# A change to a kernel

A Trainium2 kernel in Tile. Each change is traced through the code before it is run; then its result is given, and at the end why.

## The inputs

From the reference program:

~~~python
D_MODEL = 1024
BATCH = 1
SEQ = 512
DEPTH = 1
HGRN_HEADS = 8
HGRN_DK = 128
HGRN_DV = D_MODEL // HGRN_HEADS
HGRN_KEY_WIDTH = HGRN_HEADS * HGRN_DK
HGRN_WIDTH = HGRN_HEADS * HGRN_DV
HGRN_CHUNK = 64
HYENA_WIDTH = D_MODEL
HYENA_SHORT = 3
HYENA_BANDS = 16
HYENA_EMB = 1 + 2 * HYENA_BANDS
HYENA_FILTER_HIDDEN = 64
HYENA_MIN_DECAY = -math.log(1e-2) / 1.5
HYENA_MAX_DECAY = -math.log(1e-2) / 0.3
PEER_HEADS = 8
PEER_NKEYS = 128
PEER_EXPERTS = PEER_NKEYS * PEER_NKEYS
PEER_QDIM = 256
PEER_TOPK = 16
PEER_TOKEN_BLOCK = 128
N_BRANCHES = 2
IN_SPLITS = (HGRN_KEY_WIDTH, 2 * HGRN_KEY_WIDTH, 3 * HGRN_KEY_WIDTH,
             3 * HGRN_KEY_WIDTH + HGRN_WIDTH, 3 * HGRN_KEY_WIDTH + 2 * HGRN_WIDTH,
             3 * HGRN_KEY_WIDTH + 2 * HGRN_WIDTH + 3 * HYENA_WIDTH)
IN_COLS = 3 * HGRN_KEY_WIDTH + 2 * HGRN_WIDTH + 3 * HYENA_WIDTH + N_BRANCHES * D_MODEL
RMS_EPS = 1e-6
kernel_name = "hgrn2_hyena_peer_hybrid_block"
~~~

The reference program's inputs, by name, type and shape:

~~~text
x: float32 [1, 512, 1024]
norm_mix_g: float32 [1, 1024]
w_in: float32 [1, 1024, 10240]
hgrn_lb_logits: float32 [2, 1024]
hgrn_norm_g: float32 [1, 128]
hyena_conv_w: float32 [1, 3, 3072]
hyena_conv_b: float32 [1, 3072]
filt_w1: float32 [1, 33, 64]
filt_b1: float32 [1, 64]
filt_freq1: float32 [1, 64]
filt_w2: float32 [1, 64, 64]
filt_b2: float32 [1, 64]
filt_freq2: float32 [1, 64]
filt_w3: float32 [1, 64, 2048]
filt_decay: float32 [1, 2048]
hyena_bias: float32 [1, 1024]
w_branch_a: float32 [1, 1024, 1024]
w_branch_b: float32 [1, 1024, 1024]
w_out: float32 [1, 1024, 1024]
norm_ffn_g: float32 [1, 1024]
peer_w_q: float32 [1, 1024, 2048]
peer_subkeys: float32 [1, 8, 2, 128, 128]
peer_u: float32 [1, 16384, 1024]
peer_v: float32 [1, 16384, 1024]
norm_final_g: float32 [1024]
~~~

## The kernel

This version passes the check below. Parts that the changes do not touch are left out, as marked.

~~~python
import math
from contextlib import ExitStack
from itertools import chain, islice
import numpy as np
import concourse.bass as bass
import concourse.tile as tile
from concourse import mybir
F32 = mybir.dt.float32
F32R = mybir.dt.float32r
I32 = mybir.dt.int32
U32 = mybir.dt.uint32
U8 = mybir.dt.uint8
BF16 = mybir.dt.bfloat16
AF = mybir.ActivationFunctionType
ALU = mybir.AluOpType
AX = mybir.AxisListType
PSUM = bass.MemoryType.PSUM
DRAM = bass.MemoryType.DRAM
P = 128
L = 512
D = 1024
KB = D // P
TB = L // P
HEADS = 8
NK = 128
TOPK = 16
EPS = 1e-6
LEVELS = (128, 64, 32, 16, 8, 4, 2)
PAIRS = [(a, b) for a in range(TOPK) for b in range(TOPK) if (a + 1) * (b + 1) <= TOPK]
NPAIR = len(PAIRS)
NEG = -3.0e38
VEC = {}
# ... lines 33 to 38 left out
NVEC = _o
_c2 = (np.array([2 * math.pi - 6.28125], np.float32).view(np.uint32) & np.uint32(0xFFFFF000)).view(np.float32)[0]
TWO_PI = (6.28125, float(_c2), float(2 * math.pi - 6.28125 - float(_c2)))
PI_IN = float(np.float32(3.1415925))
class Ctx:
    pass
def weave(main, fill, per):
    spent = 0.0
    for c in main:
        spent += c or 0.0
        while spent >= per:
            spent -= per
            next(fill, None)
    for _ in fill:
        pass
def mixed(main, fill, n):
    for i, c in enumerate(main):
        yield c
        if i % n == n - 1:
            yield next(fill, 0.0)
    yield from fill
def advance(gen, cost):
    while cost > 0:
        cost -= next(gen, cost)
def run(gen):
    for _ in gen:
        pass
def split(nc, hi, lo, src, eng=None):
    nc.scalar.copy(hi, src)
    return (eng or nc.vector).tensor_sub(lo, src, hi).ins
def mm3(nc, out, terms, stop=True, late=0):
    n = len(terms)
    for i, ((ah, al), (bh, bl)) in enumerate(terms):
        nc.tensor.matmul(out, ah, bh, start=(i == 0), stop=False)
        nc.tensor.matmul(out, *((al, bh) if late else (ah, bl)), start=False, stop=False)
    for i, ((ah, al), (bh, bl)) in enumerate(terms):
        nc.tensor.matmul(out, *((ah, bl) if late else (al, bh)), start=False, stop=(stop and i == n - 1))
def vcol(C, name, i=0, n=1):
    o, w = VEC[name]
    return C.vec[:, o + i : o + i + n]
def log_table(C, after=None):
    if after is None:
        return C.nc.scalar.preload_act_table_set("natural_log_exp_and_others").ins
    with C.tc.issue_after(after):
        return C.nc.scalar.preload_act_table_set("natural_log_exp_and_others").ins
def rstd_from(C, out, ms, scale):
    C.nc.scalar.activation(out, ms, AF.Ln, scale=scale, bias=C.eps)
    C.nc.scalar.activation(out, out, AF.Exp, scale=-0.5)
def fetch_w(C, src):
    raw = C.wraw.tile([P, KB, P], F32, name="wraw")
    C.nc.sync.dma_start(raw, src)
    return raw
def load_w(C, src, raw=None, eng=None):
    nc = C.nc
    if raw is None:
        raw = fetch_w(C, src)
    hi = C.whi.tile([P, KB, P], F32R, name="whi")
    lo = C.whi.tile([P, KB, P], F32R, name="wlo")
    split(nc, hi, lo, raw, eng)
    return hi, lo
def proj(C, src, xh, xl, eng=None):
    hi, lo = load_w(C, src, eng=eng)
    ps = C.ps_mm.tile([P, L], F32, name="ps_mm")
    mm3(C.nc, ps, [((hi[:, k], lo[:, k]), (xh[:, k], xl[:, k])) for k in range(KB)])
    return ps
def proj_halves(C, srcs, xh, xl, between=None, raws=(None, None)):
    made = []
    for src, raw in zip(srcs, raws):
        hi, lo = load_w(C, src, raw)
        made.append((hi, lo, C.ps_mm.tile([P, L], F32, name="ps_mm")))
    for half in range(2):
        ts_ = slice(half * L // 2, (half + 1) * L // 2)
        for hi, lo, ps in made:
            mm3(C.nc, ps[:, ts_], [((hi[:, k], lo[:, k]), (xh[:, k, ts_], xl[:, k, ts_])) for k in range(KB)])
        if half == 0 and between:
            between()
    return [ps for _, _, ps in made]
def block_kernel(tc, a):
    nc = tc.nc
    with ExitStack() as ctx:
        const = ctx.enter_context(tc.tile_pool(name="const", bufs=1))
        ident = const.tile([P, P], F32, name="ident")
        ones = const.tile([P, P], F32, name="ones")
        nc.vector.memset(ones, 1.0)
        vec = const.tile([P, NVEC], F32, name="vec")
        nc.scalar.dma_start(ident, a["ident"])
        epsc = const.tile([P, 1], F32, name="epsc")
        nc.vector.memset(epsc, EPS)
        C = Ctx()
        C.fetch_vec = lambda: nc.scalar.dma_start(vec, a["vec"])
        C.nc, C.tc, C.a, C.ident, C.ones, C.vec, C.eps = nc, tc, a, ident, ones, vec, epsc
        C.outer = ctx
        dp = ctx.enter_context(tc.tile_pool(name="dram", bufs=1, space=DRAM))
        C.Gd = dp.tile([12, P, P * 32], F32, name="Gd")
        C.hd = dp.tile([L, D], F32, name="hd")
        C.kept = dp.tile([KEPT, P, 2, ND], F32, name="kept")
# ... lines 135 to 137 left out
def turn(C, xn, xh, xl, tb):
    nc = C.nc
    ts_ = slice(tb * P, tb * P + P)
    for half in range(2):
        pt = C.ps_x.tile([P, 512], F32, name="ps_x")
        for j in range(4):
            k = half * 4 + j
            nc.tensor.transpose(pt[:, j * P : j * P + P], xn[:, k * P : k * P + P], C.ident)
        ks = slice(half * 4, half * 4 + 4)
        src = pt.rearrange("p (j t) -> p j t", j=4)
        C.turned = nc.scalar.copy(xh[:, ks, ts_], src).ins
        nc.vector.tensor_sub(xl[:, ks, ts_], src, xh[:, ks, ts_])
FIRST_CONV = (8, 16)
def mixer(C):
    nc, tc, a = C.nc, C.tc, C.a
    wctx = C.wctx = ExitStack()
    C.wraw = wctx.enter_context(tc.tile_pool(name="wraw", bufs=3))
    C.whi = wctx.enter_context(tc.tile_pool(name="whi", bufs=2))
    C.ps_mm = wctx.enter_context(tc.tile_pool(name="ps_mm", bufs=3, space=PSUM))
    C.xctx = ExitStack()
    C.ps_x = C.xctx.enter_context(tc.tile_pool(name="ps_x", bufs=5, space=PSUM))
    xctx = ExitStack()
    xp = xctx.enter_context(tc.tile_pool(name="xp", bufs=1))
    xh = xp.tile([P, KB, L], F32R, name="xh")
    xl = xp.tile([P, KB, L], F32R, name="xl")
    with tc.tile_pool(name="norm", bufs=1) as n1, tc.tile_pool(name="norm2", bufs=TB) as n2:
        log_table(C)
        C.fetch_vec()
        gm = n1.tile([1, D], F32, name="gm")
        gps = [C.ps_x.tile([P, 512], F32, name="ps_x") for _ in range(2)]
        xns, raws = [], []
        for tb in range(TB):
            xn = n2.tile([P, D], F32, name="xn")
            nc.sync.dma_start(xn, a["x"][tb * P : tb * P + P])
            xns.append(xn)
            if tb == 0:
                nc.scalar.dma_start(gm, a["g_mix"])
                for c, pg in enumerate(gps):
                    nc.tensor.matmul(pg, C.ones[0:1], gm[:, c * 512 : c * 512 + 512], start=True, stop=True)
            elif tb < 3:
                raws.append(fetch_w(C, a["w_in"][40 + FIRST_CONV[tb - 1]]))
        for tb, xn in enumerate(xns):
            rs = token_rstd(C, n2, xn, "nrs")
            for c, pg in enumerate(gps):
                xc = xn[:, c * 512 : c * 512 + 512]
                nc.vector.scalar_tensor_tensor(xc, xc, rs, pg, op0=ALU.mult, op1=ALU.mult)
            turn(C, xn, xh, xl, tb)
    rctx = ExitStack()
    branch = rctx.enter_context(tc.tile_pool(name="branch", bufs=1, side="right"))
    C.yb = mg = branch.tile([P, KB, L], F32, name="yb")
    gctx = ExitStack()
    gbp = gctx.enter_context(tc.tile_pool(name="gates_b", bufs=1, side="right"))
    gts = [gbp.tile([P, L], F32, name=f"gt{db}") for db in range(4)]
    def gates_b():
        for db in range(KB):
            ps = proj(C, a["w_in"][72 + db], xh, xl)
            nc.scalar.activation(gts[db], ps, AF.Sigmoid)
            yield
    fill = gates_b()
    with ExitStack() as c2:
        hyena(C, c2, xh, xl, raws, fill)
    with tc.tile_pool(name="gb", bufs=1) as cp:
        gts += [cp.tile([P, L], F32, name=f"gt{db}") for db in range(4, KB)]
        next(fill)
        yh = cp.tile([P, KB, L], F32R, name="yh")
        yl = cp.tile([P, KB, L], F32R, name="yl")
# ... lines 204 to 210 left out
    ap = rctx.enter_context(tc.tile_pool(name="branch_a", bufs=1, side="right"))
    ya = ap.tile([P, KB, L], F32, name="ya")
    ga = ap.tile([P, KB, L], F32, name="ga")
    with ExitStack() as c2:
        rest = hgrn(C, c2, xh, xl, ya, ga)
    with tc.tile_pool(name="yah", bufs=1, side="right") as yp:
        yh = yp.tile([P, KB, L], F32R, name="yah")
        yl = yp.tile([P, KB, L], F32R, name="yal")
        for k in range(KB):
            split(nc, yh[:, k], yl[:, k], ya[:, k])
        run(rest)
        log_table(C, nc.scalar.activation(ga, ga, AF.Sigmoid).ins)
        xctx.close()
        C.woctx = ExitStack()
        wo = C.wo = C.woctx.enter_context(tc.tile_pool(name="wo", bufs=1))
        mh = wo.tile([P, KB, L], F32R, name="mgh")
        ml = wo.tile([P, KB, L], F32R, name="mgl")
        C.wos = []
        w2 = C.woctx.enter_context(tc.tile_pool(name="gwa", bufs=2))
        for db in range(KB):
            ps = proj(C, a["w_a"][db], yh, yl)
            t = w2.tile([P, L], F32, name="gt")
# ... lines 233 to 239 left out
def load_wo(C, pool, c):
    nc = C.nc
    if c % 2 == 0:
        C.wos.append((pool.tile([P, KB, 2 * P], F32R, name=f"woh{c}"), pool.tile([P, KB, 2 * P], F32R, name=f"wol{c}")))
    hi, lo = C.wos[c // 2]
    o = (c % 2) * P
    raw = C.wraw.tile([P, KB, P], F32, name="wraw")
    nc.sync.dma_start(raw, C.a["w_o"][c])
    split(nc, hi[:, :, o : o + P], lo[:, :, o : o + P], raw)
def reverse(ap):
    step, n = ap.ap[1]
    return bass.AP(ap.tensor, ap.offset + step * (n - 1), [ap.ap[0], [-step, n]])
def hyena(C, ctx, xh, xl, raws, fill):
    nc, tc, a = C.nc, C.tc, C.a
    cp = ctx.enter_context(tc.tile_pool(name="hyc", bufs=1))
    w2 = ctx.enter_context(tc.tile_pool(name="hyw", bufs=2))
    HC = 256
    FH = 64
    NJ = HC // P
    H = L // 2
    LOW = 32
    def one_row(name):
        t = cp.tile([P, HC], F32R, name=name)
        nc.vector.memset(t.bitcast(F32), 0.0)
        return t
    def split_row(t, src):
        nc.scalar.copy(t[0:1], src)
        nc.vector.tensor_sub(t[LOW : LOW + 1], src, t[0:1])
    first = dict(zip(FIRST_CONV, proj_halves(C, (None, None), xh, xl, raws=raws)))
    def conv(dst, blk):
        ps = first.pop(blk, None) or proj(C, a["w_in"][40 + blk], xh, xl)
        nc.scalar.activation(dst, ps, AF.Identity, scale=vcol(C, "cw1", blk), bias=vcol(C, "cb", blk))
        nc.vector.scalar_tensor_tensor(dst[:, 1:], ps[:, : L - 1], vcol(C, "cw0", blk), dst[:, 1:], op0=ALU.mult, op1=ALU.add)
        nc.vector.scalar_tensor_tensor(dst[:, : L - 1], ps[:, 1:], vcol(C, "cw2", blk), dst[:, : L - 1], op0=ALU.mult, op1=ALU.add)
    dft = {}
    hid2 = cp.tile([2 * FH, L], F32R, name="hid2")
    alt = cp.tile([P, H + 2], F32R, name="alt")
    altc = cp.tile([P, 1], F32R, name="altc")
    def setup(once):
        for name, w in (("ce", H + 2), ("so", H), ("co", H), ("se", H), ("coT", H), ("soT", H + 2)):
            hi = cp.tile([P, 2, w], F32R, name=name + "h")
            lo = cp.tile([P, 2, w], F32R, name=name + "l")
            for t in range(2):
                raw = once.tile([P, L], F32, name="dftraw", tag="ow", bufs=3)[:, :w]
# ... lines 284 to 286 left out
        raw = once.tile([P, L], F32, name="dftraw", tag="ow", bufs=3)
# ... lines 288 to 293 left out
        zT = w2.tile([P, L], F32, name="zT", tag="x1")[:33]
        nc.sync.dma_start(zT, a["zT"])
        fw1 = once.tile([33, FH], F32, name="fw1")
        nc.sync.dma_start(fw1, a["f_w1"])
        fw2 = once.tile([FH, FH], F32, name="fw2")
        nc.sync.dma_start(fw2, a["f_w2"])
        def sine_layer(dst, ps, b, q):
            arg = once.tile([P, L], F32, name="arg", tag="ow", bufs=3)[:FH]
            kf = once.tile([P, L], F32, name="kf", tag="ow", bufs=3)[:FH]
            nc.vector.tensor_scalar(arg, ps, vcol(C, b)[:FH], vcol(C, q)[:FH], op0=ALU.add, op1=ALU.mult)
            MAGIC = 1.5 * 2.0**23
            nc.vector.tensor_scalar(kf, arg, 1.0 / (2 * math.pi), MAGIC, op0=ALU.mult, op1=ALU.add)
            nc.vector.tensor_scalar(kf, kf, -MAGIC, None, op0=ALU.add)
            for c in TWO_PI:
                nc.vector.scalar_tensor_tensor(arg, kf, -c, arg, op0=ALU.mult, op1=ALU.add)
            nc.vector.tensor_scalar(arg, arg, PI_IN, -PI_IN, op0=ALU.min, op1=ALU.max)
            nc.scalar.activation(dst, arg, AF.Sin)
        hid1 = w2.tile([P, L], F32, name="hid1", tag="vv")[:FH]
        ps = C.ps_x.tile([P, L], F32, name="ps_x")
        nc.tensor.matmul(ps[:FH], fw1, zT, start=True, stop=True)
        sine_layer(hid1, ps[:FH], "f_b1", "f_q1")
        ps = C.ps_x.tile([P, L], F32, name="ps_x")
        nc.tensor.matmul(ps[:FH], fw2, hid1, start=True, stop=True)
        hid = w2.tile([P, L], F32, name="hid", tag="vv")[:FH]
# ... lines 318 to 320 left out
    def ft(dst, mat, fb, src, mid=None):
        mh, ml = dft[mat]
        sl = slice(fb * P, fb * P + P)
        mm3(nc, dst, [((mh[:, t, sl], ml[:, t, sl]), (src[0][:, t], src[1][:, t])) for t in range(2)], stop=mid is None, late=1)
        if mid is not None:
            nc.tensor.matmul(dst, alt[:, sl], mid, start=False, stop=True)
    def nyquist(dst, src, mid):
        for t in range(2):
            nc.tensor.matmul(dst, altc, src[0][:, t], start=(t == 0), stop=False)
            nc.tensor.matmul(dst, altc, src[1][:, t], start=False, stop=False)
        nc.tensor.matmul(dst, alt[:, 0:1], mid, start=False, stop=True)
    def psum(w=HC):
        return C.ps_x.tile([P, L], F32, name="ps_x")[:, :w]
    def hl(pool, shape, name, **kw):
        tag = kw.pop("tag", name)
        return (pool.tile(shape, F32R, name=name + "h", tag=tag + "h", **kw),
                pool.tile(shape, F32R, name=name + "l", tag=tag + "l", **kw))
    um, YN = one_row("um"), one_row("YN")
    mid = [one_row(f"fm{q}") for q in range(2)]
    for half in range(D // HC):
        x0 = cp.tile([P, NJ, L], F32, name="x0")
        u = cp.tile([P, NJ, L], F32, name="u")
        us = hl(cp, [P, 2, HC], "us")
        ud = hl(cp, [P, 2, HC], "ud")
        for j in range(NJ):
            cb = half * NJ + j
            x1 = w2.tile([P, L], F32, name="x1")
            vv = w2.tile([P, L], F32, name="vv")
# ... lines 349 to 352 left out
            sd = w2.tile([P, 2, H], F32, name="sd", bufs=1)
# ... lines 354 to 361 left out
            js = slice(j * P, j * P + P)
            for q, dst in enumerate((us, ud)):
                split(nc, dst[0][:, :, js], dst[1][:, :, js], pt[:, q * HC : q * HC + HC].rearrange("p (t c) -> p t c", t=2))
            pm = psum(P)
# ... lines 366 to 368 left out
        if half == 0:
            with tc.tile_pool(name="hyo", bufs=1, side="right") as once:
                setup(once)
        fw3 = w2.tile([2 * FH, 2, HC], F32, name="fw3", bufs=1)
# ... lines 373 to 375 left out
        fw3h = w2.tile([2 * FH, 2, HC], F32R, name="fw3h", bufs=1)
        fw3l = w2.tile([2 * FH, 2, HC], F32R, name="fw3l", bufs=1)
# ... lines 378 to 380 left out
        decb = w2.tile([P, 2, HC], F32, name="decb", bufs=1)
        with tc.issue_after(C.turned):
            for dr in range(2):
                o = dr * D + half * HC
                nc.scalar.dma_start(decb[:, dr], a["f_decay"][:, o : o + HC].to_broadcast([P, HC]))
            nc.scalar.activation(decb, decb, AF.Abs)
        pm_ = w2.tile([P, 2, 4, HC], F32, name="pm", bufs=1)
        for t in range(TB):
            win = w2.tile([P, 2, HC], F32, name="win")
# ... lines 390 to 402 left out
        for q in range(2):
            fh, fl = hl(cp, [P, 4, HC], f"f{q}")
            for o, op in ((0, ALU.add), (2, ALU.subtract)):
                t_ = w2.tile([P, 2, HC], F32, name="fold", tag="win")
                nc.vector.tensor_tensor(t_, pm_[:, q, 0:2], pm_[:, q, 2:4], op=op)
                split(nc, fh[:, o : o + 2], fl[:, o : o + 2], t_)
                fold.append((fh[:, o : o + 2], fl[:, o : o + 2]))
        ps_, pd_, ms_, md_ = fold
        kA, kB = [], []
        for fb in range(4):
            odd, b = fb // 2, fb % 2
            ps = psum()
            ft(ps, "co" if odd else "ce", b, pd_ if odd else ps_, None if odd else mid[0])
            k_ = cp.tile([P, HC], F32, name=f"kA{fb}")
            if fb == 0:
                nc.scalar.activation(k_, ps, AF.Identity, scale=vcol(C, "kscale"))
            else:
                nc.scalar.mul(k_, ps, 2.0 / 1024)
            kA.append(k_)
            ps = psum()
            ft(ps, "so" if odd else "se", b, ms_ if odd else md_, mid[1] if odd else None)
            k_ = cp.tile([P, HC], F32, name=f"kB{fb}")
            nc.scalar.mul(k_, ps, 2.0 / 1024)
            kB.append(k_)
        kN = w2.tile([1, HC], F32, name="kN", bufs=1)
        ps = psum()
# ... lines 429 to 432 left out
        for fb in range(4):
            odd, b = fb // 2, fb % 2
            ru = psum()
            ft(ru, "co" if odd else "ce", b, ud if odd else us, None if odd else um)
            su = psum()
            ft(su, "so" if odd else "se", b, us if odd else ud, um if odd else None)
            t1 = w2.tile([P, HC], F32, name="t1")
            t2 = w2.tile([P, HC], F32, name="t2")
# ... lines 441 to 444 left out
            t3 = w2.tile([P, HC], F32, name="t3", tag="t1")
            t4 = w2.tile([P, HC], F32, name="t4", tag="t2")
# ... lines 447 to 453 left out
        yn = w2.tile([1, HC], F32, name="yn", bufs=1)
        nc.vector.tensor_mul(yn, un[:1], kN)
        split_row(YN, yn)
        for j in range(NJ):
# ... lines 458 to 461 left out
            for b in range(2):
                for Y, fb, mat in ((Yr, b, "ce"), (Yi, 2 + b, "soT")):
                    terms.append(((Y[0][:, fb, cs], Y[1][:, fb, cs]), (dft[mat][0][:, b], dft[mat][1][:, b])))
            mm3(nc, pe, terms, stop=False)
            nc.tensor.matmul(pe, YN[:, cs], alt, start=False, stop=True)
            po = psum(H)
            terms = []
            for b in range(2):
                for Y, fb, mat in ((Yr, 2 + b, "coT"), (Yi, b, "se")):
                    terms.append(((Y[0][:, fb, cs], Y[1][:, fb, cs]), (dft[mat][0][:, b], dft[mat][1][:, b])))
            mm3(nc, po, terms)
            y = w2.tile([P, L], F32, name="yconv")
            ya_ = w2.tile([P, H], F32, name="yodd")
# ... lines 475 to 480 left out
def hgrn(C, ctx, xh, xl, ya, ga):
    nc, tc, a = C.nc, C.tc, C.a
    cp = ctx.enter_context(tc.tile_pool(name="hgc", bufs=1))
    lb = cp.tile([P, HEADS], F32, name="lb")
    omlb = cp.tile([P, HEADS], F32, name="omlb")
    lbs = cp.tile([P, HEADS], F32, name="lbs")
    mx = cp.tile([P, HEADS], F32, name="lbmx")
    e0 = cp.tile([P, 2, HEADS], F32, name="lbe")
# ... lines 489 to 497 left out
    masks = cp.tile([P, len(LEVELS), P], U8, name="masks")
    with tc.tile_pool(name="mskf", bufs=1) as mp:
        mf = mp.tile([P, len(LEVELS), P], F32, name="mf")
        nc.scalar.dma_start(mf, a["masks"])
        nc.vector.tensor_copy(masks, mf)
    smask = cp.tile([P, L], F32, name="smask")
    nc.scalar.dma_start(smask, a["smask"])
    w1 = ctx.enter_context(tc.tile_pool(name="hgw1", bufs=1))
    w2 = ctx.enter_context(tc.tile_pool(name="hgw", bufs=2))
    def ap(t, off, dims):
        base = t[:]
        return bass.AP(base.tensor, base.offset + off, [base.ap[0]] + dims)
    st = {}
    def project(hd):
        raw = w2.tile([P, 4, L], F32, name="raw")
        for j, blk in enumerate((8 + hd, 16 + hd, hd, 32 + hd)):
            ps = proj(C, a["w_in"][blk], xh, xl)
            nc.scalar.copy(raw[:, j], ps)
            yield
        st[hd] = [raw]
    def values(hd):
        ps = proj(C, a["w_in"][24 + hd], xh, xl)
        vT = w1.tile([P, L], F32, name="vT")
        nc.scalar.copy(vT, ps)
        st[hd].append(vT)
    def transposed(hd):
        vT = st[hd].pop()
        pt = C.ps_x.tile([P, L], F32, name="ps_x")
        for t in range(TB):
            nc.tensor.transpose(pt[:, t * P : t * P + P], vT[:, t * P : t * P + P], C.ident)
        vh = w2.tile([P, TB, P], F32, name="vh")
        nc.scalar.copy(vh, pt.rearrange("p (t c) -> p t c", t=TB))
        st[hd].insert(1, vh)
    def gates():
        for db in range(KB):
            ps = proj(C, a["w_in"][64 + db], xh, xl)
            nc.scalar.copy(ga[:, db], ps)
            yield
    def sigmoids(hd):
        raw = st[hd][0]
        KQ = w2.tile([P, 3, L], F32, name="KQ")
        sg = w1.tile([P, 2, L], F32, name="sg")
        so = w2.tile([P, 2, L], F32, name="so")
        lf = w1.tile([P, 2, L + 1], F32, name="lf")
# ... lines 542 to 550 left out
    def scores(hd):
        raw, vh, KQ, so, lf = st[hd]
        Z = w1.tile([P, 2, L], F32, name="Z")
        nc.vector.tensor_tensor_scan(Z[:, 0], smask, lf[:, 0, 1:], 0.0, op0=ALU.mult, op1=ALU.add)
        nc.vector.tensor_tensor_scan(Z[:, 1], lf[:, 1, :L], smask, 0.0, op0=ALU.add, op1=ALU.mult)
        sct = w2.tile([P, 4, P], F32, name="sct")
        ksum = w1.tile([P, L], F32, name="ksum")
        nc.vector.tensor_add(ksum, KQ[:, 0], KQ[:, 2])
        pd = C.ps_x.tile([P, L], F32, name="ps_x")
# ... lines 560 to 562 left out
        nc.scalar.copy(sct, pd.rearrange("p (c t) -> p c t", c=4))
        yield 2.0
        tot = w1.tile([P, 2, 4], F32, name="tot")
        nc.vector.tensor_copy(tot[:, 0], Z[:, 0, P - 1 :: P])
        nc.vector.tensor_add(tot[:, 1], Z[:, 1, P - 1 :: P], lf[:, 1, P::P])
        edec = w1.tile([P, 2, 4], F32, name="edec")
        nc.scalar.activation(edec, tot, AF.Exp)
        EZ = w1.tile([P, 2, L], F32, name="EZ")
        E0 = w1.tile([P, 2, L], F32, name="E0")
        nc.vector.tensor_tensor(EZ.rearrange("p d (c i) -> p d c i", i=P), tot[:, :, :, None].to_broadcast([P, 2, 4, P]),
                                Z.rearrange("p d (c i) -> p d c i", i=P), op=ALU.subtract)
        nc.scalar.activation(EZ, EZ, AF.Exp)
        nc.scalar.activation(E0, Z, AF.Exp)
        nc.vector.tensor_mul(EZ, KQ[:, 0:2], EZ)
        nc.vector.tensor_mul(E0, KQ[:, 1:3], E0)
        yield 4.0
        S = w1.tile([P, 2, 3, P], F32, name="S")
        for dr in range(2):
            src = EZ[:, 0] if dr == 0 else E0[:, 1]
            pt = C.ps_x.tile([P, L], F32, name="ps_x")
            for j in range(3):
                c = j + dr
                nc.tensor.transpose(pt[:, j * P : j * P + P], src[:, c * P : c * P + P], C.ident)
            KT = w1.tile([P, 3, P], F32, name=f"KT{dr}")
            nc.scalar.copy(KT, pt[:, : 3 * P].rearrange("p (j k) -> p j k", j=3))
            pst = C.ps_x.tile([P, L], F32, name="ps_x")
            for j in range(3):
                c = j + dr
                nc.tensor.matmul(pst[:, j * P : j * P + P], KT[:, j], vh[:, c], start=True, stop=True)
            p3 = pst.rearrange("p (j k) -> p j k", k=P)
            order = (0, 1, 2) if dr == 0 else (2, 1, 0)
            prev = None
            for j in order:
                c = j + dr
                if prev is None:
                    nc.vector.tensor_copy(S[:, dr, j], p3[:, j])
                else:
                    nc.vector.scalar_tensor_tensor(S[:, dr, j], S[:, dr, prev], edec[:, dr, c : c + 1], p3[:, j],
                                                   op0=ALU.mult, op1=ALU.add)
                prev = j
            yield 1.4 * dr
        for li, m in enumerate(LEVELS):
            hm, nb = m // 2, L // m
            Dt = w2.tile([P, 2, L], F32, name="Dt")
            KM = w2.tile([P, 2, L], F32, name="KM")
            h5 = lambda t: t.rearrange("p d (n s i) -> p d n s i", s=2, i=hm)
            ref = ap(Z, hm - 1, [[L + 1, 2], [m, nb], [0, hm]])
            z5, d5, k5 = h5(Z), h5(Dt), h5(KM)
            q5 = KQ.rearrange("p d (n s i) -> p d n s i", s=2, i=hm)
# ... lines 612 to 617 left out
            pl = C.ps_x.tile([P, L], F32, name="ps_x")
# ... lines 619 to 621 left out
            nc.vector.copy_predicated(sct, masks[:, li : li + 1, :].to_broadcast([P, 4, P]),
                                      pl.rearrange("p (c t) -> p c t", c=4))
            yield 3.1
        st[hd] += [sct, S, EZ, E0]
        if hd < HEADS - 1:
            st[hd].append(e.ins)
    def outputs(hd):
        raw, vh, KQ, so, lf, sct, S, EZ, E0 = st[hd]
        po = C.ps_x.tile([P, L], F32, name="ps_x")
# ... lines 631 to 637 left out
        o2 = w1.tile([P, L], F32, name="o2")
        nc.scalar.activation(o2, po, AF.Square)
        st[hd] += [po, o2]
    def normed(hd):
        so, po, o2 = st[hd][3], st[hd][-2], st[hd][-1]
        pm = C.ps_x.tile([P, L], F32, name="ps_x")
        nc.tensor.matmul(pm, C.ones, o2, start=True, stop=True)
        rs = w1.tile([P, L], F32, name="hrs")
        rstd_from(C, rs, pm, 1.0 / P)
        nc.vector.tensor_mul(rs, po, rs)
        nc.vector.scalar_tensor_tensor(ya[:, hd], rs, vcol(C, "hg"), so[:, 1], op0=ALU.mult, op1=ALU.mult)
    def beside(hd, work):
        for i, c in enumerate(work):
            if i == 0 and hd:
                normed(hd - 1)
            yield c
    gate = gates()
    run(project(0))
    sigmoids(0)
    values(0)
    transposed(0)
    for hd in range(HEADS):
        last = hd == HEADS - 1
        weave(scores(hd), beside(hd, islice(gate, KB - 3) if last else project(hd + 1)), 5.2 if last else 6.0)
        if not last:
            with tc.issue_after(st[hd].pop()):
# ... lines 664 to 666 left out
        if not last:
            transposed(hd + 1)
    next(gate)
    normed(HEADS - 1)
    return gate
def token_rstd(C, pool, src, name):
    nc = C.nc
    junk = pool.tile([P, D], F32, name="junk", bufs=1)
    ms = pool.tile([P, 1], F32, name=name)
    nc.scalar.activation(junk, src, AF.Square, accum_out=ms)
    rstd_from(C, ms, ms, 1.0 / D)
    return ms
GTB = 0
DTB = (1, 2, 3)
ND = len(DTB) * P
T0 = DTB[0] * P
RING = 14
KEPT = 19
LEFT = 4
UB = 2
MIX = 3
STEPS = 3.6
BEHIND = 3
LAG = 4
GQ = 32
NG = ND // GQ
WEIGHT = 2.25
END = 8
CHOICE = 0.39
BATCH = 0.15
LAST = 3
GR = 4
AHEAD = 3
GBUFS = 6
GAHEAD = 4
def peer(C, ctx, mh, ml):
    nc, tc, a = C.nc, C.tc, C.a
    cp = ctx.enter_context(tc.tile_pool(name="prc", bufs=1, side="right"))
    xh = cp.tile([P, KB, L], F32R, name="pxh")
    xl = cp.tile([P, KB, L], F32R, name="pxl")
    xg = cp.tile([P, D], F32, name="xg")
    gate = cp.tile([P, TB, P], F32, name="gate")
    eid = cp.tile([P, TB, P], F32, name="eid")
    v16 = cp.tile([P, TB, 16, TOPK], F32, name="v16")
    i16 = cp.tile([P, TB, 16, TOPK], U32, name="i16")
    pio = cp.tile([P, NPAIR, TOPK // 2], BF16, name="pio")
    with tc.tile_pool(name="pid", bufs=1) as ip:
        pid = ip.tile([P, NPAIR], F32, name="pid")
        nc.scalar.dma_start(pid, a["pair"].to_broadcast([P, NPAIR]))
        nc.vector.tensor_copy(pio, pid[:, :, None].to_broadcast([P, NPAIR, TOPK // 2]))
    iota = cp.tile([P, P, 4], BF16, name="iota")
    nc.gpsimd.iota(iota, pattern=[[1, P], [0, 4]], base=0, channel_multiplier=0, allow_small_or_imprecise_dtypes=True)
    gidx = cp.tile([P, P], I32, name="gidx")
    gdot = cp.tile([P, P], F32, name="gdot")
    gw = cp.tile([P, P], F32, name="gw")
    def chosen(pool, tb, part, ahead=2):
        return select(C, pool, tb, part, v16, i16, gate, eid, pio, ahead)
    projected(C, mh, ml, xh, xl, xg)
    rowctx = ExitStack()
    ring = rowctx.enter_context(tc.tile_pool(name="ring", bufs=RING // 2 + 1, side="right"))
    puctx = ExitStack()
    sgctx = ExitStack()
    pu = puctx.enter_context(tc.tile_pool(name="pu", bufs=UB, side="right"))
    s0 = sgctx.enter_context(tc.tile_pool(name="sg", bufs=1, side="right")).tile([P, 16, P], F32, name="s0")
# ... lines 731 to 733 left out
    def split_u(r):
        raw = pu.tile([P, KB, P], F32, name="uraw", bufs=3)
        nc.sync.dma_start(raw, a["uT"][r])
        uh = pu.tile([P, KB, P], F32R, name="uh")
        ul = pu.tile([P, KB, P], F32R, name="ul")
        ins = split(nc, uh, ul, raw, nc.gpsimd if looping else None)
        if looping:
            anchor[0] = ins
        factors[r] = uh, ul
    def act_row():
        r = order.pop(0)
        if r not in factors:
            split_u(r)
        if order:
            split_u(order[0])
        uh, ul = factors.pop(r)
        pa = C.ps_row.tile([P, 512], F32, name="ps_a")
        mm3(nc, pa[:, :ND], [((uh[:, k], ul[:, k]), (xh[:, k, T0 : T0 + ND], xl[:, k, T0 : T0 + ND])) for k in range(KB)])
        if r % 2 == 0:
            acts[r // 2] = ring.tile([P, 2, ND], F32, name="gact")
        g = acts[r // 2]
        last_gelu[0] = nc.scalar.activation(g[:, r % 2], pa[:, :ND], AF.Gelu_apprx_tanh).ins
        if r % 2 and r // 2 in kept:
            nc.scalar.dma_start(C.kept[kept.index(r // 2)], acts.pop(r // 2))
    NP = NK // 2
    kept = [p for p in range(NP) if (p + 1) * KEPT // NP > p * KEPT // NP]
    order = [r for r in range(NK) if r // 2 in kept] + [r for r in range(NK) if r // 2 not in kept]
    def act_rows():
        for _ in range(2 * KEPT + RING - LEFT):
            act_row()
            yield
    fill = act_rows()
    C.xctx.close()
    C.ps_row = ctx.enter_context(tc.tile_pool(name="ps_a", bufs=2, space=PSUM, side="right"))
    with tc.tile_pool(name="ps_s", bufs=3, space=PSUM) as C.ps_s:
        queries(C, xh, xl, v16, i16, s0, chosen, fill)
    C.wctx.close()
    with tc.tile_pool(name="gb", bufs=1) as gb, tc.tile_pool(name="slw", bufs=2) as sw, \
            tc.tile_pool(name="go", bufs=3) as go, tc.tile_pool(name="ps_g", bufs=5, space=PSUM) as ps_g:
        def best(pool):
            for hp in range(16):
                top16(C, pool, v16[:, GTB, hp], i16[:, GTB, hp], s0[:, hp])
                if hp % 2:
                    yield 0.2
            for c in chosen(pool, GTB, 0):
                yield 0.15 * c
        def main():
            rest = [(CHOICE * c for c in chosen(sw, tb, 1)) for tb in DTB]
            yield from rest[0]
            for k, tb in enumerate(DTB):
                nxt = rest[k + 1] if k + 1 < len(DTB) else best(sw)
                yield from mixed(gates_out(C, gb, go, ps_g, k, tb, gate, eid, iota), nxt, MIX if tb != DTB[-1] else 2)
        weave(main(), fill, 1.0)
    sgctx.close()
    pg = rowctx.enter_context(tc.tile_pool(name="pg", bufs=2))
    pv = rowctx.enter_context(tc.tile_pool(name="pv", bufs=AHEAD + 1))
    swctx = ExitStack()
    sw = swctx.enter_context(tc.tile_pool(name="slw2", bufs=1))
    ps_o = ctx.enter_context(tc.tile_pool(name="ps_o", bufs=1, space=PSUM))
    acc = [[ps_o.tile([P, 512], F32, name=f"acc{t}{c}") for c in range(2)] for t in range(len(DTB))]
    gacc = xg
    def gather(gp, tab, j):
        t = gp.tile([P, D], F32, name="grow")
        with tc.issue_after(anchor[0]):
            nc.gpsimd.indirect_dma_start(out=t, out_offset=None, in_=tab,
                                         in_offset=bass.IndirectOffsetOnAxis(ap=gidx[:, j : j + 1], axis=0))
        return t
    def gathered():
        yield from chosen(sw, GTB, 1, 1)
        nc.vector.tensor_copy(gidx, eid[:, GTB])
        swctx.close()
        gp = rowctx.enter_context(tc.tile_pool(name="gp", bufs=GBUFS))
        asked = chain(((a["u"], j) for j in range(P)), ((a["v"], j) for j in range(P)))
        there = [gather(gp, *q) for q in islice(asked, GAHEAD)]
        def row():
            there.extend(gather(gp, *q) for q in islice(asked, 1))
            return there.pop(0)
        for j in range(P):
            t = row()
            nc.vector.scalar_tensor_tensor(t, t, 1.0, xg, op0=ALU.mult, op1=ALU.mult, accum_out=gdot[:, j : j + 1])
            yield 1.2
        nc.scalar.activation(gw, gdot, AF.Gelu_apprx_tanh)
        nc.vector.tensor_mul(gw, gw, gate[:, GTB])
        for j in range(P):
            t = row()
            if j == 0:
                nc.vector.tensor_scalar(gacc, t, gw[:, 0:1], None, op0=ALU.mult)
            else:
                nc.vector.scalar_tensor_tensor(gacc, t, gw[:, j : j + 1], gacc, op0=ALU.mult, op1=ALU.add)
            yield 1.2
    prep = {}
    def split_v(r):
        vl = pv.tile([P, D], F32R, name="vl")
        vh = pv.tile([P, D], F32R, name="vh")
        raw = pv.tile([P, D], F32, name="vraw", bufs=3)
        nc.sync.dma_start(raw, a["v"][r * P : r * P + P])
        split(nc, vh, vl, raw)
        prep[r] = vh, vl
    def gated(p):
        r = 2 * p
        if r % GR == 0:
            gt = pg.tile([P, NG, GR * GQ], F32, name="gt")
            nc.sync.dma_start(gt, C.Gd[:, :, r * GQ : (r + GR) * GQ].rearrange("g p x -> p g x"))
            prep["gt"] = gt.rearrange("p g (r t) -> p r g t", t=GQ)
        if p in kept:
            g = pg.tile([P, 2, ND], F32, name="gkept", bufs=1)
            nc.sync.dma_start(g, C.kept[kept.index(p)])
        else:
            g = acts.pop(p)
        g4 = g.rearrange("p r (g t) -> p r g t", t=GQ)
        nc.vector.tensor_mul(g4, g4, prep["gt"][:, r % GR : r % GR + 2])
        gh = pg.tile([P, 2, ND], F32R, name="gh", bufs=3)
        gl = pg.tile([P, 2, ND], F32R, name="gl", bufs=3)
        split(nc, gh, gl, g)
        prep["g", p] = gh, gl
    def combine(r, ks=range(len(DTB)), cs=range(2)):
        vh, vl = prep[r]
        gh, gl = (t[:, r % 2] for t in prep["g", r // 2])
        for k in ks:
            ts_ = slice(k * P, k * P + P)
            for c in cs:
                ds_ = slice(c * 512, c * 512 + 512)
                nc.tensor.matmul(acc[k][c], gh[:, ts_], vh[:, ds_], start=(r == 0), stop=False)
                nc.tensor.matmul(acc[k][c], gh[:, ts_], vl[:, ds_], start=False, stop=False)
                nc.tensor.matmul(acc[k][c], gl[:, ts_], vh[:, ds_], start=False, stop=(r == NK - 1))
    def rows():
        for r in range(AHEAD - 1):
            split_v(r)
        for _ in range(LEFT - 1):
            act_row()
            yield 3.5
        gated(0)
        act_row()
        split_v(AHEAD - 1)
        gated(1)
        yield 3.5
        n = len(order)
        for r in range(NK):
            while order and (n - len(order)) * (NK - END) < (r + 1) * n:
                act_row()
                if not order:
                    log_table(C, last_gelu[0])
                    puctx.close()
                    fetch_residual()
            if r + AHEAD < NK:
                split_v(r + AHEAD)
            if r % 2 == 0 and r // 2 + 2 < NP:
                gated(r // 2 + 2)
            if r < NK - LAST:
                combine(r)
            elif r == NK - 1:
                for k in range(len(DTB)):
                    for c in range(2):
                        for q in range(NK - LAST, NK):
                            combine(q, (k,), (c,))
            yield WEIGHT
    fin = {}
    def fetch_residual():
        fin["pool"] = fp = rowctx.enter_context(tc.tile_pool(name="fin", bufs=1, side="right"))
        fin["g"] = gf = fp.tile([P, D], F32, name="gf")
        nc.scalar.dma_start(gf, a["g_fin"].to_broadcast([P, D]))
        for tb in range(TB):
            fin[tb] = fp.tile([P, D], F32, name=f"ht{tb}")
            nc.scalar.dma_start(fin[tb], C.hd[tb * P : tb * P + P])
    looping.append(True)
    weave(rows(), gathered(), 1.0)
    fp = fin["pool"]
    rss = {}
    def summed(tb):
        ht = fin[tb]
        junk = fp.tile([P, D], F32, name="junk")
        ms = fp.tile([P, 2], F32, name=f"ms{tb}")
        for c in range(2):
            ds_ = slice(c * 512, c * 512 + 512)
            nc.vector.tensor_add(ht[:, ds_], ht[:, ds_], gacc[:, ds_] if tb == GTB else acc[DTB.index(tb)][c])
            nc.scalar.activation(junk[:, ds_], ht[:, ds_], AF.Square, accum_out=ms[:, c : c + 1])
        rs = rss[tb] = fp.tile([P, 1], F32, name=f"rs{tb}")
        nc.vector.tensor_add(rs, ms[:, 0:1], ms[:, 1:2])
        rstd_from(C, rs, rs, 1.0 / D)
    def scaled(tb):
        for c in range(2):
            ds_ = slice(c * 512, c * 512 + 512)
            nc.vector.scalar_tensor_tensor(fin[tb][:, ds_], fin[tb][:, ds_], rss[tb], fin["g"][:, ds_], op0=ALU.mult, op1=ALU.mult)
            (nc.sync, nc.scalar)[c].dma_start(a["out"][tb * P : tb * P + P, ds_], fin[tb][:, ds_])
    summed(GTB)
    scaled(GTB)
    for k, tb in enumerate(DTB):
        summed(tb)
        if k:
            scaled(DTB[k - 1])
    scaled(DTB[-1])
    rowctx.close()
def projected(C, mh, ml, xh, xl, xg):
    nc, tc, a = C.nc, C.tc, C.a
    with tc.tile_pool(name="wo4", bufs=1) as w4, tc.tile_pool(name="wo2", bufs=2) as wo2:
        load_wo(C, w4, 6)
        load_wo(C, w4, 7)
        gfn = w4.tile([P, D], F32, name="gfn")
        nc.scalar.dma_start(gfn, a["g_ffn"].to_broadcast([P, D]))
        xns = []
        for tb in range(TB):
            h = wo2.tile([P, D], F32, name="h")
            nc.scalar.dma_start(h, a["x"][tb * P : tb * P + P])
            ts_ = slice(tb * P, tb * P + P)
            for c, (hi, lo) in enumerate(C.wos):
                ps = C.ps_mm.tile([P, L], F32, name="ps_mm")
# ... lines 940 to 943 left out
            xn = xg if tb == GTB else wo2.tile([P, D], F32, name="xn")
            nc.vector.scalar_tensor_tensor(xn, h, rs, gfn, op0=ALU.mult, op1=ALU.mult)
            xns.append(xn)
            if tb:
                turn(C, xns[tb - 1], xh, xl, tb - 1)
        C.first = proj_halves(C, [a["w_q"][hp] for hp in range(2)], xh, xl, lambda: turn(C, xns[TB - 1], xh, xl, TB - 1))
    C.woctx.close()
def queries(C, xh, xl, v16, i16, s0, chosen, fill):
    nc, tc, a = C.nc, C.tc, C.a
    with tc.tile_pool(name="slc", bufs=1) as cp, tc.tile_pool(name="slw0", bufs=2) as w2, tc.tile_pool(name="slw1", bufs=2) as sw:
        sk = cp.tile([P, 16, P], F32, name="sk")
        nc.scalar.dma_start(sk, a["skT"])
        def scores(hp, ps):
            qT = w2.tile([P, L], F32, name="qT")
            nc.scalar.copy(qT, ps)
            pt = C.ps_s.tile([P, 512], F32, name="ps_s")
            for tb in range(TB):
                nc.tensor.matmul(pt[:, tb * P : tb * P + P], qT[:, tb * P : tb * P + P], sk[:, hp], start=True, stop=True)
            pt = pt.rearrange("p (t n) -> p t n", t=TB)
            s = w2.tile([P, len(DTB), P], F32, name="s")
            nc.scalar.copy(s, pt[:, DTB[0] : DTB[-1] + 1])
            nc.scalar.copy(s0[:, hp], pt[:, GTB])
            for k, tb in enumerate(DTB):
                top16(C, w2, v16[:, tb, hp], i16[:, tb, hp], s[:, k])
        early = chain(*(chosen(sw, tb, 0) for tb in DTB))
        for hp in range(16):
            scores(hp, C.first[hp] if hp < 2 else proj(C, a["w_q"][hp], xh, xl))
            if hp >= HEADS - 1:
                advance(early, STEPS)
                next(fill)
        for _ in range(BEHIND):
            advance(early, STEPS)
            next(fill)
        run(early)
def pair_groups(lo, hi, o=0):
    out = []
    for aa in range(TOPK):
        b0, nb = lo // (aa + 1), hi // (aa + 1) - lo // (aa + 1)
        if out and out[-1][2:4] == [b0, nb]:
            out[-1][1] += 1
        elif nb:
            out.append([aa, 1, b0, nb, o])
        o += nb
    return out, o
FIRST, NFIRST = pair_groups(0, TOPK // 2)
OTHERS, _ = pair_groups(TOPK // 2, TOPK, NFIRST)
PAIR_ID = [PAIRS.index((x, y)) for g in (FIRST, OTHERS) for a0, na, b0, nb, _ in g
           for x in range(a0, a0 + na) for y in range(b0, b0 + nb)]
def select(C, w2, tb, part, v16, i16, gate, eid, pio, ahead=2):
    nc = C.nc
    H = HEADS // 2
    hs = slice(part * 2 * H, part * 2 * H + 2 * H)
    ks = slice(part * H * TOPK, part * H * TOPK + H * TOPK)
    i16f = w2.tile([P, 2 * H, TOPK], F32, name="i16f")
    nc.vector.tensor_copy(i16f, i16[:, tb, hs])
    ctop = w2.tile([P, H, TOPK], F32, name="ctop")
    cpos = w2.tile([P, H, TOPK], U32, name="cpos")
    cs = w2.tile([P, H, NPAIR], F32, name="cs")
    ci = w2.tile([P, H, NPAIR], F32, name="ci")
    i1x = w2.tile([P, H, TOPK], F32, name="i1x")
# ... lines 1004 to 1006 left out
    for dst, x1, x2, groups in ((cs, vv[:, :, 0], vv[:, :, 1], pair_groups(0, TOPK)[0]), (ci, i1x, ii[:, :, 1], FIRST + OTHERS)):
        for a0, na, b0, nb, off in groups:
            nc.vector.tensor_tensor(
                dst[:, :, off : off + na * nb].rearrange("p h (a b) -> p h a b", b=nb),
                x1[:, :, a0 : a0 + na, None].to_broadcast([P, H, na, nb]),
                x2[:, :, None, b0 : b0 + nb].to_broadcast([P, H, na, nb]), op=ALU.add)
    yield 2.0
    for hd in range(H):
        top16(C, w2, ctop[:, hd], cpos[:, hd], cs[:, hd])
    yield 2.5
    ex = w2.tile([P, H, TOPK], F32, name="ex")
    sm = w2.tile([P, H], F32, name="sm")
    mx = w2.tile([P, H], F32, name="mx")
    nc.vector.tensor_reduce(mx, ctop, axis=AX.X, op=ALU.max)
    nc.vector.tensor_tensor(ex, ctop, mx[:, :, None].to_broadcast([P, H, TOPK]), op=ALU.subtract)
    cpf = w2.tile([P, H, TOPK], BF16, name="cpf")
    nc.vector.tensor_copy(cpf, cpos)
    yield 1.0
    found = []
    def reduce():
        out, terms = found.pop(0)
        nc.vector.reduce_sum(out, terms, axis=AX.X)
    H2, K2 = 2, TOPK // 2
    for hd in range(0, H, H2):
        for k0, n in ((0, NFIRST), (K2, NPAIR)):
            one = w2.tile([P, H2, NPAIR, K2], BF16, name="one", bufs=2)
            terms = w2.tile([P, H2, K2, NPAIR], F32, name="exp", bufs=ahead + 1)
            nc.vector.tensor_tensor(one[:, :, :n], pio[:, None, :n].to_broadcast([P, H2, n, K2]),
                                    cpf[:, hd : hd + H2, None, k0 : k0 + K2].to_broadcast([P, H2, n, K2]), op=ALU.is_equal)
            nc.vector.tensor_mul(terms[:, :, :, :n], one[:, :, :n].rearrange("p h j k -> p h k j"),
                                 ci[:, hd : hd + H2, None, :n].to_broadcast([P, H2, K2, n]))
            out = eid[:, tb, ks].rearrange("p (h k) -> p h k", k=TOPK)[:, hd : hd + H2, k0 : k0 + K2]
            found.append((out, terms[:, :, :, :n]))
            if len(found) > ahead:
                reduce()
            yield 0.7 if k0 == 0 else 1.3
        if hd == 0:
            nc.scalar.activation(ex, ex, AF.Exp)
    nc.vector.reduce_sum(sm, ex, axis=AX.X)
    nc.vector.reciprocal(sm, sm)
    nc.vector.tensor_tensor(gate[:, tb, ks].rearrange("p (h k) -> p h k", k=TOPK), ex,
                            sm[:, :, None].to_broadcast([P, H, TOPK]), op=ALU.mult)
    while found:
        reduce()
def gates_out(C, gb, go, ps_g, k, tb, gate, eid, iota):
    nc = C.nc
    i1 = gb.tile([P, P], F32, name="i1")
    i2 = gb.tile([P, P], F32, name="i2")
    ii = gb.tile([P, P], I32, name="ii")
    nc.vector.tensor_copy(ii, eid[:, tb])
    nc.vector.tensor_scalar(ii, ii, 127, None, op0=ALU.bitwise_and)
    nc.vector.tensor_copy(i2, ii)
    nc.vector.tensor_sub(i1, eid[:, tb], i2)
    nc.vector.tensor_scalar(i1, i1, 1.0 / 128, None, op0=ALU.mult)
    tr = gb.tile([P, P // 4, 2, 4], BF16, name="tr", bufs=2)
    tg = gb.tile([P, P], F32, name="tg", bufs=2)
    pt = ps_g.tile([P, 512], F32, name="ps_g")
    for j, src in enumerate((i1, i2, gate[:, tb])):
        nc.tensor.transpose(pt[:, j * P : j * P + P], src, C.ident)
    nc.scalar.copy(tr.rearrange("p b j t -> p j b t"), pt[:, : 2 * P].rearrange("p (j b t) -> p j b t", j=2, t=4))
    nc.scalar.copy(tg, pt[:, 2 * P : 3 * P])
    NB = P // 4
    made, prods = {}, {}
    for b in range(NB + LAG + 1):
        if b < NB:
            one = go.tile([P, 2, P, 4], BF16, name="one", bufs=3)
            rows = go.tile([P, 4, P], F32, name="rows", bufs=LAG + 2)
            own = go.tile([P, 4, P], F32, name="own", bufs=LAG + 2)
            nc.vector.tensor_tensor(one, iota[:, None].to_broadcast([P, 2, P, 4]),
                                    tr[:, b, :, None, :].to_broadcast([P, 2, P, 4]), op=ALU.is_equal)
            nc.scalar.copy(rows, one[:, 0].rearrange("p i t -> p t i"))
            nc.vector.tensor_tensor(own, one[:, 1].rearrange("p i t -> p t i"),
                                    tg[:, b * 4 : b * 4 + 4, None].to_broadcast([P, 4, P]), op=ALU.mult)
            made[b] = rows, own
        if LAG <= b < NB + LAG:
            rows, own = made.pop(b - LAG)
            pg = prods[b - LAG] = ps_g.tile([P, 512], F32, name="ps_g")
            for q in range(4):
                nc.tensor.matmul(pg[:, q * P : q * P + P], own[:, q], rows[:, q], start=True, stop=True)
        if b > LAG:
            g, t0 = divmod((b - LAG - 1) * 4, GQ)
            if t0 == 0:
                Gs = gb.tile([P, P, GQ], F32, name="Gs", bufs=2)
            nc.scalar.copy(Gs[:, :, t0 : t0 + 4], prods.pop(b - LAG - 1).rearrange("p (t i) -> p i t", t=4))
            if t0 + 4 == GQ:
                nc.sync.dma_start(C.Gd[k * (P // GQ) + g], Gs.rearrange("p i t -> p (i t)"))
        yield BATCH
def top16(C, pool, val, idx, src):
    nc = C.nc
    rest = pool.tile(list(src.shape), F32, name="rest", tag=f"rest{src.shape[-1]}")
    nc.vector.max(val[:, 0:8], src)
    nc.vector.max_index(idx[:, 0:8], val[:, 0:8], src)
    nc.vector.match_replace(rest, val[:, 0:8], src, NEG)
    nc.vector.max(val[:, 8:16], rest)
    nc.vector.max_index(idx[:, 8:16], val[:, 8:16], rest)
def constants():
    H = L // 2
    n = np.arange(H)
    def trig(f, k, t):
        return f(2 * np.pi * ((k[None, :] * t[:, None]) % (2 * L)) / (2 * L))
# ... lines 1107 to 1135 left out
def layout(inputs):
    A = {k: np.asarray(v) for k, v in inputs.items()}
# ... lines 1138 to 1161 left out
    def put(name, v):
        o, wd = VEC[name]
        v = v.reshape(-1)
        if v.shape[0] == 64:
            vec[:64, o] = v
        else:
            vec[:, o : o + wd] = v.reshape(wd, P).T
    out["g_mix"] = ca(A["norm_mix_g"])
# ... lines 1170 to 1186 left out
def kernel(**inputs):
    import concourse.bacc as bacc
    from concourse.bass_utils import run_bass_kernel_spmd
    arrays = layout(inputs)
    nc = bacc.Bacc("TRN2", target_bir_lowering=False, num_devices=1)
    args = {k: nc.dram_tensor("in_" + k, v.shape, mybir.dt.from_np(v.dtype), kind="ExternalInput").ap()
            for k, v in arrays.items()}
    args["out"] = nc.dram_tensor("out", (L, D), F32, kind="ExternalOutput").ap()
    with tile.TileContext(nc) as tc:
        block_kernel(tc, args)
    r = run_bass_kernel_spmd(nc, [{"in_" + k: v for k, v in arrays.items()}], core_ids=[0])
    return np.asarray(r.results[0]["out"]).reshape(1, L, D)
~~~

## The check

Each version is built for the chip and then run in the instruction-level simulator with its race detector on. The run must end, and the outputs must be finite and agree with the reference within bounds. A version can fail by a data race, a semaphore race, a deadlock, NaN or inf, wrong values, a read of memory that it has not written, or a refusal by the build. The simulator fills memory that was never written with NaN and refuses most reads of bytes that still belong to an earlier tile. Tile gives a tile its slot at its first write; tiles of one tag take their slots in the order in which the code first writes them, while other ready work may be reordered; a deadlock over slots is found when the kernel is built. The race detector takes semaphore waits and drains, with what follows from them, as order. Queue order serves between TensorE's matmuls and transposes, except in the row-tile case below; on another engine it does not order a compute instruction's write after an earlier compute instruction's read, whatever the distance. It also counts as data races, when nothing orders them, two engines on one PSUM bank and 32-partition quadrant, reads included; two matmuls from different row tiles of one tiling mode into one bank and quadrant; and two Pool instructions in which different Q7 cores both read or both write the same 16 partitions, the cores being counted from each operand's start partition. A wait on an engine's compute instruction covers its earlier compute instructions. Most reads of SBUF or PSUM bytes last written under another tensor's name are refused, padding included.

## Change 1, to the kernel above

~~~diff
--- before.py
+++ after.py
@@ -577,6 +577,7 @@
         nc.vector.tensor_mul(E0, KQ[:, 1:3], E0)
         yield 4.0
         S = w1.tile([P, 2, 3, P], F32, name="S")
+        KTs = []
         for dr in range(2):
             src = EZ[:, 0] if dr == 0 else E0[:, 1]
             pt = C.ps_x.tile([P, L], F32, name="ps_x")
@@ -585,6 +586,9 @@
                 nc.tensor.transpose(pt[:, j * P : j * P + P], src[:, c * P : c * P + P], C.ident)
             KT = w1.tile([P, 3, P], F32, name=f"KT{dr}")
             nc.scalar.copy(KT, pt[:, : 3 * P].rearrange("p (j k) -> p j k", j=3))
+            KTs.append(KT)
+        yield 2.0
+        for dr, KT in enumerate(KTs):
             pst = C.ps_x.tile([P, L], F32, name="ps_x")
             for j in range(3):
                 c = j + dr
@@ -600,7 +604,6 @@
                     nc.vector.scalar_tensor_tensor(S[:, dr, j], S[:, dr, prev], edec[:, dr, c : c + 1], p3[:, j],
                                                    op0=ALU.mult, op1=ALU.add)
                 prev = j
-            yield 1.4 * dr
         for li, m in enumerate(LEVELS):
             hm, nb = m // 2, L // m
             Dt = w2.tile([P, 2, L], F32, name="Dt")
@@ -681,16 +684,17 @@
 ND = len(DTB) * P
 T0 = DTB[0] * P
 RING = 14
-KEPT = 19
-LEFT = 4
+KEPT = 22
+LEFT = 6
 UB = 2
 MIX = 3
-STEPS = 3.6
-BEHIND = 3
+EARLY = 2
+STEPS = 3.0
+BEHIND = 2
 LAG = 4
 GQ = 32
 NG = ND // GQ
-WEIGHT = 2.25
+WEIGHT = 1.5
 END = 8
 CHOICE = 0.39
 BATCH = 0.15
@@ -774,15 +778,14 @@
             for hp in range(16):
                 top16(C, pool, v16[:, GTB, hp], i16[:, GTB, hp], s0[:, hp])
                 if hp % 2:
-                    yield 0.2
-            for c in chosen(pool, GTB, 0):
-                yield 0.15 * c
+                    yield 0.4
         def main():
-            rest = [(CHOICE * c for c in chosen(sw, tb, 1)) for tb in DTB]
+            rest = [(CHOICE * c for part in range(2) if part or k >= EARLY for c in chosen(sw, tb, part))
+                    for k, tb in enumerate(DTB)]
             yield from rest[0]
             for k, tb in enumerate(DTB):
                 nxt = rest[k + 1] if k + 1 < len(DTB) else best(sw)
-                yield from mixed(gates_out(C, gb, go, ps_g, k, tb, gate, eid, iota), nxt, MIX if tb != DTB[-1] else 2)
+                yield from mixed(gates_out(C, gb, go, ps_g, k, tb, gate, eid, iota), nxt, MIX)
         weave(main(), fill, 1.0)
     sgctx.close()
     pg = rowctx.enter_context(tc.tile_pool(name="pg", bufs=2))
@@ -799,12 +802,16 @@
                                          in_offset=bass.IndirectOffsetOnAxis(ap=gidx[:, j : j + 1], axis=0))
         return t
     def gathered():
-        yield from chosen(sw, GTB, 1, 1)
+        for part in range(2):
+            yield from chosen(sw, GTB, part, 1)
         nc.vector.tensor_copy(gidx, eid[:, GTB])
         swctx.close()
         gp = rowctx.enter_context(tc.tile_pool(name="gp", bufs=GBUFS))
         asked = chain(((a["u"], j) for j in range(P)), ((a["v"], j) for j in range(P)))
-        there = [gather(gp, *q) for q in islice(asked, GAHEAD)]
+        there = []
+        for q in islice(asked, GAHEAD):
+            there.append(gather(gp, *q))
+            yield 1.2
         def row():
             there.extend(gather(gp, *q) for q in islice(asked, 1))
             return there.pop(0)
@@ -861,16 +868,18 @@
             split_v(r)
         for _ in range(LEFT - 1):
             act_row()
-            yield 3.5
+            yield 5.0
         gated(0)
         act_row()
         split_v(AHEAD - 1)
         gated(1)
-        yield 3.5
+        yield 5.0
         n = len(order)
         for r in range(NK):
+            spent = WEIGHT
             while order and (n - len(order)) * (NK - END) < (r + 1) * n:
                 act_row()
+                spent += WEIGHT
                 if not order:
                     log_table(C, last_gelu[0])
                     puctx.close()
@@ -886,7 +895,7 @@
                     for c in range(2):
                         for q in range(NK - LAST, NK):
                             combine(q, (k,), (c,))
-            yield WEIGHT
+            yield spent
     fin = {}
     def fetch_residual():
         fin["pool"] = fp = rowctx.enter_context(tc.tile_pool(name="fin", bufs=1, side="right"))
@@ -965,7 +974,7 @@
             nc.scalar.copy(s0[:, hp], pt[:, GTB])
             for k, tb in enumerate(DTB):
                 top16(C, w2, v16[:, tb, hp], i16[:, tb, hp], s[:, k])
-        early = chain(*(chosen(sw, tb, 0) for tb in DTB))
+        early = chain(*(chosen(sw, tb, 0) for tb in DTB[:EARLY]))
         for hp in range(16):
             scores(hp, C.first[hp] if hp < 2 else proj(C, a["w_q"][hp], xh, xl))
             if hp >= HEADS - 1:
~~~

### Trace

1. The hunks in order.
- `scores`: `KTs` collects tiles `KT0` and `KT1` (pool `hgw1`, bufs 1). The loop over `dr` splits into two, with `yield 2.0` between them, and `yield 1.4 * dr` goes. PSUM tag `ps_x` is touched.
- Constants: `KEPT` 19→22 (DRAM tile `kept`, row order), `LEFT` 4→6, new `EARLY = 2`, `STEPS` 3.0, `BEHIND` 2, `WEIGHT` 1.5.
- `best`/`main`: `best` no longer runs `chosen(pool, GTB, 0)`. `rest` is a list of generators with an inner `part` loop. `MIX` is used everywhere.
- `gathered`: both parts of GTB run in pool `slw2`, and the first gathers get yields.
- `rows`: new weights and `spent`.
- `queries`: `early` covers `DTB[:EARLY]`, that is tb 1 and 2.

2. `scores`. Are both KT tiles alive at once without a slot clash? Their names are `f"KT{dr}"`, so there are two tags with one slot each, each written once per head. `ps_x` takes pt0, pt1, then pst0, pst1, each read by a copy or by the S updates. During `yield 2.0` the filler may emit project work (`ps_mm`) or `normed`'s `pm` (`ps_x`). For `hd` > 0 the previous head's `po` is live until `normed`. The first filler step comes when spent reaches 2 + 4 = 6, the same yield as before the change, because the threshold is 6.0. For the last head the threshold 5.2 is also reached at the yield of 4.0. `pt` readers do not depend on later `ps_x` tiles, so no slot cycle forms. `S`, `edec` and `vh` keep their writers and shapes, and the `KT[:, j]` operands are unchanged.

3. Row counts. `act_rows` emits 2·22 + 14 − 6 = 52 rows: 44 kept, then 8 unkept. `rows` adds 5, then `gated(0)`, then 1 more, so 14 unkept rows (7 pairs) exist. The ring has 14//2 + 1 = 8 slots. Pairs 0 and 1 are unkept (1·22//64 = 0, 2·22//64 = 0), so `acts.pop(0)` and `acts.pop(1)` find their keys. Pair 2 is kept (66//64 = 1).

4. Main loop: n = 128 − 58 = 70. Rows done after trip r are c = ceil(70(r+1)/120), capped at 70. Is `acts.pop(p)` ever early? With q = p+1, the need is 2(q − 22q//64) and the supply is 14 + ceil(7(2q−5)/12).
- q = 3: pair 2 is kept, so nothing is needed from the ring; supply 15.
- q = 52: need 70, supply 72.
- q = 58: need 78, supply 79.
- q = 61: need 82, supply 83.
- q = 63: need 84, supply 14 + 70 = 84.
Both rows of each pair are there at these tightest points.

5. Ring occupancy. At r = 0, 15 rows make 8 tiles of which 2 are consumed: 6 live. At r = 10, 21 rows make 11 tiles with 5 consumed: 6 live. At r = 40, 38 rows make 19 tiles with 15 consumed: 4 live. The peak is 7, just before `gated(0)`, under 8 slots. `order` empties when 69·120 < 70(r+1), at r = 118, so `fetch_residual` runs before `fin["pool"]` is used.

6. `C.kept` is `dp.tile([KEPT, P, 2, ND])` and follows the constant. `kept` holds 22 pairs with indices 0..21, in bounds.

7. `queries`. Fill steps: hp 7..15 gives 9, plus BEHIND 2, equals 11 of 52, so `next(fill)` never runs dry. `early` reads `v16[:, tb]` for hp 0..7 (part 0), and scoring hp = 7 precedes the first advance. `run(early)` completes it. This writes `eid` and `gate` columns 0..63 (`ks = part*64 .. +64`) for tb 1 and tb 2 only.

8. `main` then has to supply columns 64..127 for tb 1 and 2, and 0..127 for tb 3. The changed expression:
`rest = [(CHOICE * c for part in range(2) if part or k >= EARLY for c in chosen(sw, tb, part)) for k, tb in enumerate(DTB)]`
Which `k` and `tb` does each generator see? Python evaluates at once only the outermost iterable of a generator expression. Formerly that was `chosen(sw, tb, 1)`, which bound tb at creation. Now it is `range(2)`. The condition `k >= EARLY` and the call `chosen(sw, tb, part)` run at iteration time and read the comprehension's variables through closure cells. The list is complete before `yield from rest[0]`, so the cells hold k = 2, tb = 3. The later `for k, tb in enumerate(DTB)` in `main` binds different variables, since a comprehension has its own scope.

9. By hand. `rest[0]`: part 0 gives `0 or 2 >= 2`, true, so `chosen(sw, 3, 0)` runs; part 1 gives `chosen(sw, 3, 1)`. It writes `eid[:, 3]` and `gate[:, 3]`, not `eid[:, 1, 64:128]`. `rest[1]` and `rest[2]` repeat tb 3. No generator calls `chosen` with tb 1 or 2.

10. First consumer: k = 0, tb = 1, `gates_out` runs `nc.vector.tensor_copy(ii, eid[:, tb])`, reading all 128 columns of tb 1. Could another writer have filled columns 64..127? `eid` is written in `select` through `out = eid[:, tb, ks]...`. Its callers are `early` (part 0, tb 1 and 2), `rest` (tb 3 only) and `gathered` (GTB = 0). No memset of `eid` is printed. Lines are left out in `select`, but they precede the pair sums and `select` is never called for this (tb, part). The left-out lines after `s0` in `peer` stand where `looping`, `anchor`, `acts` and `factors` would be set up; no printed line shows a fill there. Columns 64..127 of tb 1 are thus unwritten under the name `eid`.

11. What does the simulator meet? Either never-written bytes, or bytes last written by an earlier tile at that right-side address, since pool `prc` opens after the mixer's right-side pools. Both are reads of memory this tile has not written. `gate[:, 1, 64:128]` is likewise unwritten and feeds `nc.tensor.transpose(..., src, C.ident)`. The same recurs for tb 2.

12. Remaining places. `best` is exhausted through `yield from fill` in `mixed`, so all GTB `v16` entries exist. `gathered` then runs parts 0 and 1 of GTB before `tensor_copy(gidx, eid[:, GTB])`. In `slw2`, `terms` has ahead+1 = 2 buffers, and each `reduce` follows in program order. `anchor[0]` is set by the first `split_u(order[0])` in `rows`, before any gather. `spent` only changes interleaving; gathered's roughly 14 + 4 + 256 steps fit in 30 + 1.5·198 = 327, and any rest is drained.

13. Weighing. No race, space or slot fault was found in the other hunks. The late binding in `rest` is certain on every schedule: `eid[:, 1, 64:128]` is read with no writer. That read comes before any NaN or wrong value could reach the output, so the forecast is a refused or uninitialised read at the first `gates_out`.

Verdict before the run: it reads memory that it has not written, or goes out of bounds (chance of passing: 3 in 100).

### Result

The version read memory that it had not written, or went out of bounds.

~~~text
RuntimeError: Attempt to read data for sbuf tensor eid_6790 (id: 919) accessed memory that's potentially conflicting with
  - yb_202 (line 187, 
~~~

## Trying a fix

Steps 8 to 10 found this fault. The `eid` tensor that the message names, eid_6790 (id 919), is the tile read by `gates_out`; yb_202 (line 187) matches step 11's earlier right-side tile. The message is cut after that line number. Each `rest` generator must bind its own `k` and `tb`.

~~~diff
--- before.py
+++ after.py
@@ -781,5 +781,5 @@
                     yield 0.4
         def main():
-            rest = [(CHOICE * c for part in range(2) if part or k >= EARLY for c in chosen(sw, tb, part))
+            rest = [(CHOICE * c for c in chain(*(chosen(sw, tb, part) for part in range(2) if part or k >= EARLY)))
                     for k, tb in enumerate(DTB)]
             yield from rest[0]
~~~

The `chain(...)` call is now the outermost iterable, evaluated while each `k` and `tb` is current, and `select` emits nothing until iterated. Blocks 1 and 2 get part 1, block 3 both parts, so all 128 columns of `eid` and `gate` are written before `gates_out`. Tiles and pools stay the same. The tightest row counts, 84 needed against 84 supplied, hold. A later fault hidden by the first, in order within `slw2`, remains the smaller risk. Chance of passing: 90 in 100.

The patched version passed the check.

The pass confirms that early binding cures the fault: `early` and `rest` now fill both parts for `tb` 1 and 2, and `rest[2]` both for `tb` 3. It adds no order and gives up nothing of the change. No other printed place needs the mending; the `chain(*...)` of `early` is unpacked at once. The other hunks passed only together, the row counts included, and the patched version was not run on a chip.

## Why change 1 failed

The deciding rule is Python's: a generator expression evaluates only its first iterable at creation and looks up its other names on iteration. The code shows it; the refusal of bytes last written under another tensor's name comes from the check. In the earlier kernel `chosen(sw, tb, 1)` was itself the first iterable, so `tb` was bound while the list was built. A chip would be harmed too (not run): stale bytes would act as expert ids and gates for two token blocks.

The trace in hindsight. The forecast was right, by the real cause; steps 8 to 10 decided it.

Step 2 is false where it says "During `yield 2.0` the filler may emit project work". `spent` is 0 after the `yield 4.0` (2.0 + 4.0 − 6.0), so it stands at 2.0 against 6.0; for the last head it is 0.8 + 2.0 = 2.8 against 5.2. No filler step comes there.

The counts recompute: 52 and 58 rows, n = 70, `r` = 118, ring peak 7 of 8, 327 against 274.

Step 10 left open the unprinted lines after `s0` and in `select`; the patched version passed with only the binding altered, so no other cause is needed. Step 11 left open never-written or another tile's bytes; the failing run points to the latter.

To carry over. When a generator expression is built in a loop or comprehension and iterated later, check which names stand outside its first iterable, since those are read only on iteration; a new outermost `for` moves names there that were bound at creation before. Then list, per token block and column range, who still writes each tile before its full-width read.
